# A change to a kernel

A Trainium2 kernel in Tile for eight cores. Each change is traced through the code before it is run; then its result is given, and at the end why.

## The inputs

From the reference program:

~~~python
D_MODEL = 1024
BATCH = 1
SEQ = 1024
DEPTH = 1
CHUNK = 64
D_MIX = D_MODEL
D_POOL = D_MIX // 2
POOL_WINDOWS = (2, 4, 8, 16)
N_POOL_GROUPS = len(POOL_WINDOWS)
POOL_GROUP = D_POOL // N_POOL_GROUPS
D_SGU = D_MIX - D_POOL
SGU_HEADS = 4
SGU_HEAD_DIM = D_SGU // SGU_HEADS
SGU_BLOCK = 128
D_IN = D_POOL + 2 * D_SGU
PEER_HEADS = 8
N_KEYS = 128
N_EXPERTS = N_KEYS * N_KEYS
PEER_TOPK = 16
D_QUERY = 256
D_HALF = D_QUERY // 2
PEER_TOKEN_BLOCK = 128
EPS = 1e-6
kernel_name = "hybrid_pool_sgu_peer_block"
_drawn_inputs = setup_float32
def setup_float32(seed: int = 0) -> dict:
    key = jax.random.key(0)
    ks = jax.random.split(key, 16)
    f32 = jnp.float32
    L, D = DEPTH, D_MODEL
    x = jax.random.normal(ks[0], (BATCH, SEQ, D), f32)
    norm1_g = 1.0 + 0.02 * jax.random.normal(ks[1], (L, D), f32)
    w_in = jax.random.normal(ks[2], (L, D, D_IN), f32) * D ** -0.5
    pool_w = jax.random.normal(ks[3], (L, N_POOL_GROUPS, POOL_GROUP, POOL_GROUP), f32) * POOL_GROUP ** -0.5
    pool_scale = 1.0 + 0.02 * jax.random.normal(ks[4], (L, D_POOL), f32)
    sgu_norm_g = 1.0 + 0.02 * jax.random.normal(ks[5], (L, D_SGU), f32)
    sgu_w = jax.random.normal(ks[6], (L, SGU_HEADS, SGU_BLOCK, SGU_BLOCK), f32) * SGU_BLOCK ** -0.5
    sgu_b = 1.0 + 0.02 * jax.random.normal(ks[7], (L, SGU_HEADS, SGU_BLOCK), f32)
    w_out = jax.random.normal(ks[8], (L, D_MIX, D), f32) * D_MIX ** -0.5
    norm2_g = 1.0 + 0.02 * jax.random.normal(ks[9], (L, D), f32)
    peer_wq = jax.random.normal(ks[10], (L, D, PEER_HEADS * D_QUERY), f32) * D ** -0.5
    peer_keys = jax.random.normal(ks[11], (L, 2, PEER_HEADS, N_KEYS, D_HALF), f32) * D_HALF ** -0.5
    peer_u = jax.random.normal(ks[12], (L, N_EXPERTS, D), f32) * D ** -0.5
    peer_v = jax.random.normal(ks[13], (L, N_EXPERTS, D), f32) * PEER_HEADS ** -0.5
    final_g = 1.0 + 0.02 * jax.random.normal(ks[14], (D,), f32)
    return {"x": x, "norm1_g": norm1_g, "w_in": w_in, "pool_w": pool_w,
            "pool_scale": pool_scale, "sgu_norm_g": sgu_norm_g, "sgu_w": sgu_w,
            "sgu_b": sgu_b, "w_out": w_out, "norm2_g": norm2_g, "peer_wq": peer_wq,
            "peer_keys": peer_keys, "peer_u": peer_u, "peer_v": peer_v,
            "final_g": final_g}
def setup_float32(seed=0):
    import zlib
    import numpy as np
    out = dict(_drawn_inputs(seed))
    spreads = {}
    factors = {'pool_scale': 11.663,
     'sgu_norm_g': 17.765,
     'sgu_b': 16.108,
     'norm2_g': 9.971,
     'final_g': 8.182}
    for name, (base, spread) in spreads.items():
        noise = np.random.default_rng([zlib.crc32(name.encode()), seed]).standard_normal(out[name].shape)
        drawn = base * np.exp(spread * noise) if base else spread * noise
        out[name] = __import__('jax').numpy.asarray(drawn.astype(out[name].dtype))
    for name, factor in factors.items():
        out[name] = (out[name] * factor).astype(out[name].dtype)
    return out
def setup_inputs():
    return {k: jnp.asarray(v).astype(jnp.bfloat16) for k, v in setup_float32(0).items()}
~~~

## The kernel

This version passes the check below. Parts that the changes do not touch are left out, as marked.

~~~python
from contextlib import ExitStack
import numpy as np
import ml_dtypes
import concourse.bass as bass
import concourse.tile as tile
from concourse import mybir
P = 128
ALL = [list(range(8))]
AF = mybir.ActivationFunctionType
OP = mybir.AluOpType
AX = mybir.AxisListType
F32 = mybir.dt.float32
BF = mybir.dt.bfloat16
I32 = mybir.dt.int32
NEG = -3.0e38
WINDOWS = (2, 4, 8, 16)
def input_shard_spec():
    c = ("core_a", "core_b", "hbm")
    return {"peer_wq": (None, None, c), "peer_keys": (None, None, c, None, None)}
def _bands():
    main = np.zeros((8, P, 4, P), np.float32)
    halo = np.zeros((8, 16, 4, 16), np.float32)
    for c in range(8):
        for g, w in enumerate(WINDOWS):
            for t in range(P):
                pos = c * P + t
                n = min(pos + 1, w)
                for s in range(t - n + 1, t + 1):
                    if s >= 0:
                        main[c, s, g, t] += 1.0 / n
                    else:
                        halo[c, 16 + s, g, t] += 1.0 / n
                main[c, t, g, t] -= 1.0
    b = ml_dtypes.bfloat16
    return main.reshape(8, P, 512).astype(b), halo.reshape(8, 16, 64).astype(b)
def kernel(tc: tile.TileContext, ins: dict, outs: list) -> None:
    nc = tc.nc
    out = outs[0]
    b16 = ml_dtypes.bfloat16
    x = ins["x"][0]
    w_in, w_out, wq = ins["w_in"][0], ins["w_out"][0], ins["peer_wq"][0]
    u_tab, v_tab = ins["peer_u"][0], ins["peer_v"][0]
    band_np, halo_np = _bands()
    band_d = nc.inline_tensor(band_np, name="band_c")
    bhalo_d = nc.inline_tensor(halo_np, name="bhalo_c")
    ident_d = nc.inline_tensor(np.eye(P, dtype=np.float32).astype(b16), name="ident_c")
    iota_i_d = nc.inline_tensor(np.tile(np.arange(P, dtype=np.int32), (P, 1)), name="iotai_c")
    TB, GT = 16, 32
    NS = 40
    ND = P - NS
    T2 = 0
    NU = ND - T2
    DD, XO = NU, NU - 64
    HN = ND - 80
    UB = 12
    iota_e_d = nc.inline_tensor(
        np.tile(np.repeat(np.arange(P, dtype=np.float32), TB), (P, 1)).astype(b16), name="iotae_c")
    sel_np = np.zeros((P, 8, P), np.float32)
    for s in range(8):
        for r in range(8):
            for a in range(16):
                sel_np[r * 16 + a, s, s * 16 + a] = 1.0
    sel_d = nc.inline_tensor(sel_np.reshape(P, 8 * P).astype(b16), name="sel_c")
    with (
        tc.sbuf_pool(name="mem", bufs=1) as mem,
        tc.psum_pool(name="ps", bufs=2) as pp,
    ):
        sizes = {F32: 4, I32: 4, BF: 2}
        cursor = {"E1": 152 * 1024, "L1": 168 * 1024, "G": 190 * 1024}
        limit = {"E1": 190 * 1024, "L1": 184 * 1024, "G": 212832}
        def at(off, shape, dt, name):
            return mem.tile(shape, dt, name=name, offset=off)
        def in_(region, shape, dt, name):
            n = int(np.prod(shape[1:])) * sizes[dt]
            off = cursor[region]
            cursor[region] = off + (n + 31) // 32 * 32
            assert cursor[region] <= limit[region], (region, name)
            return mem.tile(shape, dt, name=name, offset=off)
        x_own = in_("E1", [P, 1024], BF, "x_own")
        x_halo = in_("E1", [16, 1024], BF, "x_halo")
        ident = in_("G", [P, P], BF, "ident")
        w_in_s = at(114688, [P, 3, 8, 512], BF, "w_in_s")
        w_in_v = w_in.rearrange("(k p) (c n) -> p c k n", p=P, n=512)
        def load_w_in(c, k, n, eng=nc.sync):
            eng.dma_start(out=w_in_s[:, c, k:k + n, :], in_=w_in_v[:, c, k:k + n, :])
        vecs = in_("G", [24, P], BF, "vecs")
        load_w_in(2, 0, 2)
        load_w_in(2, 2, 2)
        nc.scalar.dma_start(out=ident[:], in_=ident_d[:, :])
        load_w_in(2, 4, 2, nc.scalar)
        nc.scalar.dma_start(out=vecs[0:8, :], in_=ins["norm1_g"][0].rearrange("(a b) -> a b", b=P))
        nc.scalar.dma_start(out=vecs[8:16, :], in_=ins["norm2_g"][0].rearrange("(a b) -> a b", b=P))
        nc.scalar.dma_start(out=vecs[16:20, :], in_=ins["pool_scale"][0].rearrange("(a b) -> a b", b=P))
        nc.scalar.dma_start(out=vecs[20:24, :], in_=ins["sgu_norm_g"][0].rearrange("(a b) -> a b", b=P))
        pid = nc.sync.partition_id()
        nc.sync.dma_start(out=x_own[:], in_=x[bass.ds(pid * P, P), :])
        nc.sync.dma_start(out=x_halo[:], in_=x[bass.ds((pid * P + 1008) % 1024, 16), :])
        load_w_in(2, 6, 2)
        sgu_w = in_("E1", [P, 4, P], BF, "sgu_w")
        nc.sync.dma_start(out=sgu_w[:], in_=ins["sgu_w"][0].rearrange("h (a r) j -> (h a) r j", r=4))
        for k in range(0, 8, 2):
            load_w_in(0, k, 2)
        band = in_("E1", [P, 512], BF, "band")
        bhalo = in_("E1", [P, 64], BF, "bhalo")
        nc.gpsimd.memset(bhalo[:], 0.0)
        nc.sync.dma_start(out=band[:], in_=band_d[bass.ds(pid, 1), :, :].rearrange("a p f -> (a p) f"))
        nc.sync.dma_start(out=bhalo[0:16, :], in_=bhalo_d[bass.ds(pid, 1), :, :].rearrange("a p f -> (a p) f"))
        pool_w = in_("E1", [P, 4, P], BF, "pool_w")
        nc.sync.dma_start(out=pool_w[:], in_=ins["pool_w"][0].rearrange("g c d -> c g d"))
        for k in range(0, 8, 2):
            load_w_in(1, k, 2)
        sgu_b = in_("E1", [P, 512], BF, "sgu_b")
        nc.sync.dma_start(
            out=sgu_b[:], in_=ins["sgu_b"][0].rearrange("h i -> (h i)").unsqueeze(0).to_broadcast([P, 512]))
        w_out_s = at(139264, [P, 8, 1024], BF, "w_out_s")
        w_out_v = w_out.rearrange("(k p) n -> p k n", p=P)
        for n, k, m in ((0, 0, 4), (0, 4, 4), (1, 0, 4), (1, 4, 2), (1, 6, 2)):
            nc.sync.dma_start(out=w_out_s[:, k:k + m, n * 512:(n + 1) * 512],
                              in_=w_out_v[:, k:k + m, n * 512:(n + 1) * 512])
        keys = at(106 * 1024, [P, 2, P], BF, "keys")
        nc.sync.dma_start(out=keys[:], in_=ins["peer_keys"][0, :, 0].rearrange("p k d -> k p d"))
        wq_s = at(96 * 1024, [P, 8, 256], BF, "wq_s")
        nc.sync.dma_start(out=wq_s[:], in_=wq.rearrange("(k p) n -> p k n", p=P))
        xs = in_("E1", [P, 1024], BF, "xs")
        u_v = u_tab.rearrange("(c i p) d -> c p i d", c=8, p=P)[bass.ds(pid, 1)].rearrange("c p i d -> (c p) i d")
        u_rows = u_tab.rearrange("(c e) d -> c e d", c=8)[bass.ds(pid, 1)].rearrange("c e d -> (c e) d")
        u_h = [at(16384 * n, [P, 8, 1024], BF, f"u_s{n}") for n in range(2)]
        iota_i = in_("G", [P, P], I32, "iota_i")
        EARLY = 4
        for i in range(0, EARLY, 2):
            nc.sync.dma_start(out=u_h[0][:, i:i + 2, :], in_=u_v[:, i:i + 2, :])
        nc.sync.dma_start(out=iota_i[:], in_=iota_i_d[:, :])
        nc.sync.dma_start(out=xs[64:P, :], in_=ins["norm2_g"][0].unsqueeze(0).to_broadcast([64, 1024]))
        mhalf = in_("G", [P, 1], F32, "mhalf")
        nc.gpsimd.memset(mhalf[:], -0.5)
        def rstd_of(ms, rows, nm, lo=0, eps=1e-6):
            r = in_("G", [P, 1], F32, nm + "_r")
            nc.gpsimd.tensor_scalar(r[lo:lo + rows, :], ms, eps, None, OP.add)
            nc.gpsimd.tensor_tensor(r[lo:lo + rows, :], r[lo:lo + rows, :], mhalf[lo:lo + rows, :], OP.pow)
            return r[lo:lo + rows, :]
        def keep_warm(n):
            for _ in range(n):
                pw = pp.tile([P, 512], F32, name="pw", tag="g")
                nc.tensor.matmul(pw[:], warm[:, 0:P], warm[:], start=True, stop=True)
        warm = in_("E1", [P, 512], BF, "warm")
        nc.vector.memset(warm[:], 0.0)
        wg = in_("E1", [P, 1], F32, "wg")
        nc.scalar.activation(wg[:], warm[:, 0:1], AF.Gelu_apprx_tanh)
        keep_warm(11)
        pt = pp.tile([P, 1024], BF, name="pt", tag="tr")
        nc.tensor.transpose(pt[:, 0:24], vecs[:], ident[0:24, 0:24])
        vcol = in_("G", [P, 24], F32, "vcol")
        nc.vector.tensor_copy(vcol[:], pt[:, 0:24])
        g1, g2, psc, gsg = vcol[:, 0:8], vcol[:, 8:16], vcol[:, 16:20], vcol[:, 20:24]
# ... lines 155 to 163 left out
        pt = pp.tile([P, 1024], BF, name="pt", tag="tr")
# ... lines 165 to 170 left out
        pt = pp.tile([P, 1024], BF, name="pt", tag="tr")
# ... lines 172 to 177 left out
        pa = pp.tile([P, 512], F32, name="pa", tag="a")
        pv = pp.tile([P, 512], F32, name="pv", tag="b")
        ph = pp.tile([P, 512], F32, name="ph", tag="b")
        pu = pp.tile([P, 512], F32, name="pu", tag="a")
# ... lines 182 to 187 left out
        pt = pp.tile([P, 1024], BF, name="pt", tag="tr")
# ... lines 189 to 202 left out
        pg = pp.tile([P, 512], F32, name="pg", tag="g")
# ... lines 204 to 217 left out
        pd = pp.tile([P, 512], F32, name="pd", tag="a")
# ... lines 219 to 226 left out
        py = pp.tile([P, 512], F32, name="py", tag="b")
# ... lines 228 to 233 left out
        uT = pp.tile([P, 1024], BF, name="pt", tag="tr")
# ... lines 235 to 239 left out
        ph0 = pp.tile([P, 512], F32, name="ph0", tag="a")
        ph1 = pp.tile([P, 512], F32, name="ph1", tag="b")
# ... lines 242 to 254 left out
        pts = [pp.tile([P, 1024], BF, name="pt", tag=tag) for tag in ("tr", "tr", "g")]
# ... lines 256 to 278 left out
        pt = pp.tile([P, 1024], BF, name="pt", tag="tr")
# ... lines 280 to 283 left out
        for p in range(2):
            pt = pp.tile([P, 1024], BF, name="pt", tag="tr")
# ... lines 286 to 290 left out
        for k2 in range(4):
            pk = pp.tile([P, 2, 256], F32, name="pk", tag="a" if k2 % 2 else "b")
# ... lines 293 to 299 left out
        def u_transpose(i):
            pt = pp.tile([P, 1024], BF, name="pt", tag="tr")
            for k in range(8):
                nc.tensor.transpose(pt[:, k * P:(k + 1) * P], u_h[i // 8][:, i % 8, k * P:(k + 1) * P], ident[:])
            eng = nc.scalar.copy if i % 3 else nc.vector.tensor_copy
            eng(uT_s[:, :, i * P:(i + 1) * P], pt[:].rearrange("p (k e) -> p k e", e=P))
# ... lines 306 to 317 left out
        def after_exchange(dst):
            nc.gpsimd.tensor_copy(dst, xall[0:1, 0:dst.shape[1], 0, 0:2])
# ... lines 320 to 334 left out
        for q4 in range(4):
            for i in range(2 + q4, min(EARLY, 3 + q4)):
                u_transpose(i)
            pq = pp.tile([P, 512], F32, name="pq", tag="a" if q4 % 2 else "b")
# ... lines 339 to 396 left out
        for lo, hi, sem in ((0, 2, 1), (2, 3, 4)):
            pt = pp.tile([P, 1024], BF, name="pt", tag="tr")
# ... lines 399 to 406 left out
        PZ = {}
        def u_block(b):
            i, hf = b // 2, b % 2
            pz = PZ[b] = pp.tile([P, 512], F32, name="pz", tag="a" if hf else "b")
            for k in range(8):
                nc.tensor.matmul(pz[:, 0:4 * NU], uT_s[:, k, i * P:(i + 1) * P],
                                 xall[:, hf * 4:hf * 4 + 4, k, 0:NU], start=k == 0, stop=k == 7)
        def u_act(b):
            i, hf = b // 2, b % 2
            nc.scalar.activation(act_h[i // 8][:, i % 8, hf * 4:hf * 4 + 4, :],
                                 PZ[b][:, 0:4 * NU].rearrange("p (r t) -> p r t", t=NU), AF.Gelu_apprx_tanh)
        for b in range(UB):
            u_block(b)
            u_act(b)
        order_stack = ExitStack()
        order_stack.enter_context(tc.manual_schedule())
        tasks, where = [], {}
        def task(name, eng, cost, deps=(), prio=0.0, fn=None, dma=None, need=None):
            tasks.append((prio, len(tasks), name, eng, cost, tuple(deps), fn, dma, need))
            where[name] = eng
        fin_at, clk = {}, dict(PE=0.0, DVE=0.0, ACT=0.0, POOL=0.0, SP=0.0)
        dma_busy = []
        def dma_end(ready, dur):
            for lo, hi in sorted(dma_busy):
                if ready + dur <= lo:
                    break
                ready = max(ready, hi)
            dma_busy.append((ready, ready + dur))
            return ready + dur
        U1 = 4 * NU * 8 * 0.000515
        VS = (32 - UB) * U1 + 6.0
        ST = 9.2
        NG = NS + T2
        ORDER = list(range(NG))
        TGT = {n: 3.0 + k * (VS + 5.5 * ST - 16.0) / NG for k, n in enumerate(ORDER)}
        idx = in_("G", [P, NG], I32, "idx")
        dots = in_("G", [P, NG], F32, "dots")
        act_s = in_("G", [P, NG], F32, "act_s")
        coef = in_("G", [P, NG], BF, "coef")
        ysp = pp.tile([P, 8, 64], F32, name="ysp", tag="tr")
        xr = [at(off * 1024, [P, 1024], BF, f"xr{off}") for off in (160, 180)]
        xq = [in_("G", [P, 1024], BF, "xq0"), in_("G", [P, 1024], BF, "xq1"),
              at(162 * 1024, [P, 1024], BF, "xq2"), at(12 * 1024, [P, 1024], BF, "xq3")]
        for x4 in xq:
            nc.gpsimd.memset(x4[:], 0.0)
        TMP = (184, 186, 188)
        slots = {"u": [(off, 0.0) for off in (14, 174, 176, 178, 184, 186)], "v": [(off, 0.0) for off in (28, 30, 164, 166, 182, 188)]}
        row, retired = {}, set()
        def take(kind, n):
            slots[kind].sort(key=lambda a: a[1])
            off = slots[kind].pop(0)[0]
            row[kind, n] = (at(off * 1024, [P, 1024], BF, f"{kind}r{n}"), off)
            return row[kind, n][0]
        def release(kind, n, when):
            off = row[kind, n][1]
            if off in TMP and when > VS - 14.0:
                retired.add(off)
            else:
                slots[kind].append((off, when))
        def slot_time(kind):
            def need():
                return min((w for _, w in slots[kind]), default=None)
            return need
        def retire_idle():
            for kind in slots:
                for s in list(slots[kind]):
                    if s[0] in TMP:
                        slots[kind].remove(s)
                        retired.add(s[0])
        def tmp_free():
            return 0.0 if len(retired) == 3 else None
        def fetch_x(k):
            if k < NG:
                n = ORDER[k]
                nc.sync.dma_start(out=xq[k % 4][:].rearrange("(q r) d -> q r d", r=32)[:, 0, :],
                                  in_=xs_d[n + XO:n + XO + 1, :].to_broadcast([4, 1024]))
        def gather(kind, n, tab):
            def fn():
                nc.gpsimd.indirect_dma_start(take(kind, n)[:], None, tab,
                                             bass.IndirectOffsetOnAxis(idx[:, n:n + 1], 0))
            return fn
        by_dve = set()
        def spread(k):
            if k < NG:
                nc.vector.stream_shuffle(xr[k % 2][:].bitcast(F32), xq[k % 4][:].bitcast(F32), [0] * 32)
                fetch_x(k + 4)
        def product(k, n):
            def fn():
                ug, x_n = row["u", n][0], xr[k % 2]
                spread(k + 1)
                if clk["ACT"] > clk["DVE"] + 2.5:
                    by_dve.add(n)
                    nc.vector.scalar_tensor_tensor(ug[:], ug[:], 1.0, x_n[:], OP.mult, OP.mult,
                                                   accum_out=dots[:, n:n + 1])
                    return 1.85
                nc.vector.tensor_tensor(ug[:], ug[:], x_n[:], OP.mult)
            return fn
        def total(n):
            def fn():
                e, ug = slice(n, n + 1), row["u", n][0]
                if n not in by_dve:
                    nc.scalar.activation(ug[:], ug[:], AF.Copy, accum_out=dots[:, e])
                nc.scalar.activation(act_s[:, e], dots[:, e], AF.Gelu_apprx_tanh)
                return 0.15 if n in by_dve else 1.2
            return fn
        def weight(n):
            def fn():
                nc.vector.tensor_tensor(coef[:, n:n + 1], act_s[:, n:n + 1], lT[:, 2, DD + n:DD + n + 1], OP.mult)
            return fn
        def combine(n):
            def fn():
                vr, c = row["v", n][0], n - T2
                for k in range(8):
                    nc.tensor.matmul(ysp[:, k, c:c + 1], vr[:, k * P:(k + 1) * P], coef[:, n:n + 1],
                                     start=True, stop=True)
            return fn
        def make_idx():
            nc.vector.scalar_tensor_tensor(idx[:], lT[:, 0, DD:P], 128.0, lT[:, 1, DD:P], OP.mult, OP.add)
            for k in range(4):
                nc.vector.tensor_copy(xq[k][0:1, 0:2], lT[0:1, 0, 0:2])
                fetch_x(k)
        fin_at["gl"], where["gl"] = 2.3, "SP"
        task("idx", "DVE", 0.4, (), -9.0, make_idx)
        task("x0", "DVE", 0.61, ("idx", "h00"), 1.5, lambda: spread(0))
        for k, n in enumerate(ORDER):
            tg = TGT[n]
            task(f"gu{n}", "POOL", 0.96, ("idx",), tg - 5.0, gather("u", n, u_tab), (0.65, 0.8, 1.5),
                 slot_time("u"))
            prev = (f"tk{ORDER[k - 1]}",) if k else ("x0",)
            task(f"tk{n}", "DVE", 1.23, (f"gu{n}",) + prev, tg, product(k, n))
            task(f"ac{n}", "ACT", 1.2, (f"tk{n}",), tg, total(n))
            task(f"cf{n}", "DVE", 0.07, (f"ac{n}", "gl"), -5.0, weight(n))
            if n >= T2:
                task(f"gv{n}", "POOL", 0.96, ("idx",), tg + 0.5, gather("v", n, v_tab), (0.65, 0.8, 1.5),
                     slot_time("v"))
                task(f"d{n}", "PE", 0.205, (f"cf{n}", f"gv{n}"), 50.0, combine(n))
        def load(dst, src):
            def fn():
                nc.sync.dma_start(out=dst, in_=src)
            return fn
        for k, (nm, dst, src, dur) in enumerate(
                [(f"lv{i}", v_s[:, i:i + 2, :], v_v[:, i:i + 2, :], 1.59) for i in (10, 12, 14)]
                + [("lsel", sel[:].rearrange("p a b -> p (a b)"), sel_d[:, :], 0.8),
                   ("lfg", fg[:], ins["final_g"][:].unsqueeze(0).to_broadcast([P, 1024]), 0.8)]):
            task(nm, "SP", 0.4, (f"tk{ORDER[k + 1]}",), 0.0, load(dst, src), (0.9, dur, 1.5))
        for b in range(UB, 32):
            deps = [f"U{b - 1}"] if b > UB else []
            if b - 4 >= UB:
                deps.append(f"A{b - 4}")
            task(f"U{b}", "PE", U1, deps, 1000.0 + b, lambda b=b: u_block(b))
            task(f"A{b}", "ACT", 0.38, (f"U{b}",), -8.0, lambda b=b: u_act(b))
        AB, Gs, PG = {}, {}, {}
        gfree = [0.0, 0.0]
        def g_time():
            return min(gfree) if gfree else None
        def g_time2():
            return max(gfree) if len(gfree) == 2 else None
        def g_pop():
            gfree.remove(min(gfree))
        def hots(g, part):
            def fn():
                if part == 0:
                    base = 144 if g in (1, 3) else 152
                    AB[g] = (at(base * 1024, [P, P, TB], BF, f"A{g}"),
                             at((base + 4) * 1024, [P, P, TB], BF, f"B{g}"))
                m = min(TB, ND - g * TB)
                src = lT[:, part, g * TB:g * TB + m].unsqueeze(1).to_broadcast([P, P, m])
                if part < 2:
                    nc.vector.tensor_tensor(AB[g][part][:, :, 0:m], iota_e[:, :, 0:m], src, OP.is_equal)
                else:
                    A = AB[g][0]
                    nc.vector.tensor_tensor(A[:, :, 0:m], A[:, :, 0:m], src, OP.mult)
            return fn
        def sums(g, q):
            def fn():
                A, B = AB[g]
                c, o = g // 2, g % 2 * TB
                if o == 0 and q == 0:
                    Gs[c] = Gsb[c] if c < 2 else at(96 * 1024, [P, 8, 16, TB + HN], BF, "Gs2")
                g_pop()
                PG[g, q] = pp.tile([P, 4, P], F32, name="pgm", tag="g")
                for t in range(4):
                    nc.tensor.matmul(PG[g, q][:, t, :], B[:, :, q * 4 + t], A[:, :, q * 4 + t],
                                     start=True, stop=True)
            return fn
        def sums_out(g, q):
            def fn():
                o = g % 2 * TB + q * 4
                nc.scalar.copy(Gs[g // 2][:].rearrange("p s i t -> p (s i) t")[:, :, o:o + 4],
                               PG[g, q][:].rearrange("p t f -> p f t"))
                gfree.append(clk["ACT"] + 1.0)
            return fn
        QS = (4,) * 5 + (HN // 4,)
        G_AT = (3.0, 6.5, 13.0, 17.0, VS + 8.0, VS + 18.0)
        user = {}
        for g in range(6):
            buf = 144 if g in (1, 3) else 152
            wait = [f"so{user[buf]},{q}" for q in range(4)] if buf in user else []
            user[buf] = g
            cost = 0.07 + 1.07 * min(TB, ND - g * TB) / TB
            task(f"h{g}0", "DVE", cost, wait, G_AT[g], hots(g, 0))
            task(f"h{g}1", "DVE", cost, [f"h{g}0"], G_AT[g] + 0.1, hots(g, 1))
            task(f"h{g}2", "DVE", cost, [f"h{g}1", "gl"], G_AT[g] + 0.2, hots(g, 2))
            for q in range(QS[g]):
                deps = [f"h{g}2", f"h{g}1"] + ([f"s{g},{q - 1}"] if q else [])
                if g in (4, 5):
                    deps.append("send0")
                task(f"s{g},{q}", "PE", 0.266, deps, 10.0 + g, sums(g, q), None, g_time)
                task(f"so{g},{q}", "ACT", 0.48, [f"s{g},{q}"], -3.0, sums_out(g, q))
        block = {"cc": cc, "sems": sems}
        def send_gates(c):
            def fn():
                ccn, sem = block["cc"], block["sems"][(2, 3, 0)[c]]
                inc = ccn.remote_dma_broadcast_einops(
                    Gr[c][:].rearrange("p r i t -> p r (i t)"), Gs[c][:].rearrange("p s i t -> p s (i t)"),
                    remote_sem=sem, rearrange="R p S f -> S p R f")
                ccn.wait_inc(sem, inc, acquire=[Gr[c][:]])
            return fn
        for c in range(3):
            deps = [f"so{g},{q}" for g in (2 * c, 2 * c + 1) for q in range(QS[g])]
            if c == 2:
                deps.append("swap")
            task(f"send{c}", "POOL", 0.06, deps, -6.0, send_gates(c), (0.9, 2.92 if c < 2 else 2.2, 0.5))
        late = {}
        def swap():
            cc_stack.close()
            Gr.append(at(32 * 1024, [P, 8, 16, TB + HN], BF, "Gr2"))
# ... lines 634 to 644 left out
            slots["v"] += [(46, now)]
        task("swap", "POOL", 0.3, ["A31", "send0", "send1"], -7.0, swap)
        W, Y, YS = {}, {}, {}
        FIRST = (0, 16, 32, 48, 80, 64)
        CUT = (slice(0, 512), slice(512, 768), slice(768, 1024))
        def weigh(s, n):
            def fn():
                m = HN if s == 4 else 16
                if n == 0:
                    W[s] = at((144 + 4 * (s % 2)) * 1024, [P, 16, 8, m], BF, f"W{s}")
                c, o = FIRST[s] // GT, FIRST[s] % GT
                isl = slice(n * 8, (n + 1) * 8)
                nc.vector.tensor_tensor(
                    W[s][:, isl, :, :], act_h[n][:, :, :, FIRST[s]:FIRST[s] + m],
                    Gr[c][:, :, isl, o:o + m].rearrange("p r i t -> p i r t"), OP.mult)
            return fn
        def wrow(s, i):
            return W[s][:, i].rearrange("p r t -> p (r t)")
        def v_block(s, qd):
            def fn():
                if s == 4:
                    if qd == 0:
                        Y[s] = [pp.tile([P, 4, 8 * HN], F32, name=f"yh{n}", tag="ab"[n]) for n in range(2)]
                    for k in (2 * qd, 2 * qd + 1):
                        for i in range(16):
                            nc.tensor.matmul(Y[s][k // 4][:, k % 4, :], v_s[:, i, k * P:(k + 1) * P], wrow(s, i),
                                             start=i == 0, stop=i == 15)
                    return
                if qd == 0:
                    Y[s] = [pp.tile([P, 512], F32, name="y0", tag="a"), pp.tile([P, 512], F32, name="y1", tag="b")]
                if (s, qd) == (5, 6):
                    Y[s].append(pp.tile([P, 512], F32, name="y2", tag="b"))
                if s < 5:
                    work = [(i, n) for i in range(qd * 4, qd * 4 + 4) for n in range(2)]
                else:
                    work = [(i, max(qd // 2 - 1, 0)) for i in
                            (range(qd * 4, qd * 4 + 4) if qd < 4 else range(qd % 2 * 8, qd % 2 * 8 + 8))]
                for i, n in work:
                    sl = CUT[n] if s == 5 else slice(n * 512, (n + 1) * 512)
                    nc.tensor.matmul(Y[s][n][:, 0:sl.stop - sl.start], wrow(s, i), v_s[:, i, sl],
                                     start=i == 0, stop=i == 15)
            return fn
        def y_out(s, n):
            def fn():
                if s == 4:
                    if n == 0:
                        YS[s] = at(186 * 1024, [P, 8, 8, HN], BF, "Ys4")
                    nc.scalar.copy(
                        YS[s][:, :, n * 4:n * 4 + 4, :].rearrange("p r k t -> p k r t"),
                        Y[s][n][:].rearrange("p k (r t) -> p k r t", t=HN))
                    return
                if n == 0:
                    YS[s] = at((186 + 2 * (s % 2)) * 1024, [P, 1024], BF, f"Ys{s}")
                sl = CUT[n] if s == 5 else slice(n * 512, (n + 1) * 512)
                nc.scalar.copy(YS[s][:, sl], Y[s][n][:, 0:sl.stop - sl.start])
            return fn
        def send_y(s, n=None):
            def fn():
                ccn = block["cc"]
                if n is None:
                    dst, src, sem = late["Yr"][s][:], YS[s][:], block["sems"][1 + s]
                else:
                    dst, src = late["Yr5"][n][:], YS[5][:, CUT[n]]
                    sem = block["sems"][(6, 11, 13)[n]]
                how = "R (S a) d -> S (R a) d"
                if s == 4:
                    src, how = src.rearrange("p r k t -> p r (k t)"), "R p S f -> S p R f"
                inc = ccn.remote_dma_broadcast_einops(dst, src, remote_sem=sem, rearrange=how)
                ccn.wait_inc(sem, inc, acquire=[dst])
            return fn
        for s in range(6):
            if True:
                for n in range(2):
                    deps = [f"send{s // 2}", f"A{15 if n == 0 and UB < 16 else 31}" if n or UB < 16 else "A16"]
                    if s >= 2:
                        deps.append(f"V{s - 2},3")
                    else:
                        deps += [f"so3,{q}" for q in range(4)]
                    if n:
                        deps.append(f"w{s}0")
                    task(f"w{s}{n}", "DVE", 0.07 + 0.54 * HN / 16 if s == 4 else 0.61, deps, VS + (s if s < 5 else 4.5) * ST - (12.0 if s == 4 else 7.0) + 3 * n, weigh(s, n))
            for qd in range(8 if s == 5 else 4):
                deps = ["U31" if (s, qd) == (0, 0) else f"V{s},{qd - 1}" if qd else f"V{s - 1},3"]
                if True:
                    deps.append(f"w{s}0")
                    if qd >= 2 or s == 4:
                        deps.append(f"w{s}1")
                if qd == 0 and s >= 2:
                    deps += [f"yo{s - 2},0", f"yo{s - 2},1"]
                task(f"V{s},{qd}", "PE", 32 * 8 * HN * 0.000515 if s == 4 else 1.054 if s == 5 else 2.107, deps, 2000.0 + s * 4 + qd, v_block(s, qd))
            for n in range(2 + s // 5):
                deps = [f"V{s},{3 if s < 4 else n * 2 + 1 if s == 4 else n * 2 + 3}"] + ([f"sy{s - 2}"] if s >= 2 else [])
                task(f"yo{s},{n}", "ACT", 0.3 if s == 4 else 0.48 if s < 5 or n == 0 else 0.27, deps, -4.0 + n * 0.1, y_out(s, n), None, tmp_free)
            if s < 5:
                task(f"sy{s}", "POOL", 0.06, [f"yo{s},0", f"yo{s},1", "swap"], -6.0, send_y(s), (0.9, 0.37 if s == 4 else 0.73, 0.5))
            else:
                for n in range(3):
                    task(f"sy5{n}", "POOL", 0.06, [f"yo5,{n}"], -6.0, send_y(5, n), (0.9, 0.18 if n else 0.37, 0.5))
        F = {}
        ROWS = {0: slice(0, 32), 1: slice(32, 64), 2: slice(64, 128)}
        LAST = slice(64, 96)
        def q_mats(q):
            def fn():
                if q == 2:
                    f0 = pp.tile([P, 1024], BF, name="pt", tag="tr")
                    for k in range(8):
                        nc.tensor.transpose(f0[:, k * P:(k + 1) * P], F["yT"][:, k, :], ident[:])
                    F[q] = (f0[:, 0:512], f0[:, 512:1024])
                    return
                for _ in range(2):
                    g_pop()
                F[q] = tuple(pp.tile([P, 512], F32, name=f"f{n}", tag="g") for n in range(2))
                for e in (2 * q, 2 * q + 1):
                    for n, f in enumerate(F[q]):
                        nc.tensor.matmul(f[:], sel[:, e, :], late["Yr"][e][:, n * 512:(n + 1) * 512],
                                         start=e == 2 * q, stop=e == 2 * q + 1)
            return fn
        def p_split(n):
            def fn():
                if n == 0:
                    F["hi"] = at(156 * 1024, [P, 1024], BF, "h_hi")
                    nc.scalar.copy(F["hi"][:], h_s[:])
                else:
                    F["lo"] = at(158 * 1024, [P, 1024], BF, "h_lo")
                    nc.vector.tensor_tensor(F["lo"][:], h_s[:], F["hi"][:], OP.subtract)
            return fn
        def p_start(n):
            def fn():
                if n == 0:
                    for _ in range(2):
                        g_pop()
                    F[5] = tuple(pp.tile([P, 512], F32, name=f"f{m}", tag="gga"[m])[:, 0:c.stop - c.start]
                                 for m, c in enumerate(CUT))
                for part in ("hi", "lo"):
                    nc.tensor.matmul(F[5][n], ident[:], F[part][:, CUT[n]], start=part == "hi", stop=False)
            return fn
        def p_mats(n):
            def fn():
                nc.tensor.matmul(F[5][n], sel[:, 4, :], late["Yr5"][n][:], start=False, stop=True)
            return fn
        def p_square(n):
            def fn():
                if n == 0:
                    F["fs", 5] = in_("G", [P, 3], F32, "fs5")
                    F["fj", 5] = at(184 * 1024, [P, 1024], BF, "fj5")
                sl = CUT[n]
                nc.scalar.activation(F["fj", 5][LAST, sl], F[5][n][LAST, :], AF.Square, scale=1.0 / 32,
                                     accum_out=F["fs", 5][LAST, n:n + 1])
            return fn
        def p_gain(n):
            def fn():
                if n == 0:
                    F["hg"] = at(152 * 1024, [P, 1024], F32, "hg")
                sl = CUT[n]
                nc.vector.tensor_tensor(F["hg"][LAST, sl], F[5][n][LAST, :], fg[LAST, sl], OP.mult)
            return fn
        def p_scale(n):
            def fn():
                if n == 0:
                    F["fin"] = at(144 * 1024, [P, 1024], BF, "fin5")
                    nc.vector.tensor_scalar(F["fin"][LAST, 0:640], F["hg"][LAST, 0:640], F["r3", 5], None, OP.mult)
                else:
                    nc.scalar.activation(F["fin"][LAST, 640:1024], F["hg"][LAST, 640:1024], AF.Copy,
                                         scale=F["r3", 5])
            return fn
        def p_share():
            sem = block["sems"][12]
            inc = block["cc"].remote_dma_broadcast_einops(
                late["fall"][64:80, :, :], F["fin"][64:80, :], remote_sem=sem, repeat="R p f -> S p R f")
            block["cc"].wait_inc(sem, inc, acquire=[late["fall"][64:80, :, :]])
        def p_store():
            nc.sync.dma_start(out=out[0].rearrange("(r p) d -> p r d", r=8)[64:80, :, :],
                              in_=late["fall"][64:80, :, :])
        def y_turn(part):
            def fn():
                if part == 0:
                    F["yT"] = at(146 * 1024, [P, 8, P], BF, "yT")
                    nc.vector.memset(F["yT"][:], 0.0)
                else:
                    nc.vector.tensor_copy(F["yT"][:, :, ND:P], ysp[:, :, 0:NS])
            return fn
        def y_sum():
            with nc.allow_low_precision("rounded as the other tokens' sums"):
                nc.vector.tensor_reduce(F["yT"][:, :, 80:ND],
                                        late["Yr"][4].rearrange("p r (k t) -> p k t r", t=HN), AX.X, OP.add)
        def q_add(q, n):
            def fn():
                rows, sl = ROWS[q], slice(n * 512, (n + 1) * 512)
                nc.vector.tensor_tensor(h_s[rows, sl], F[q][n][rows, :], h_s[rows, sl], OP.add)
                if q < 2:
                    gfree.append(clk["DVE"] + 0.8)
            return fn
        def q_square(q, n):
            def fn():
                rows, sl = ROWS[q], slice(n * 512, (n + 1) * 512)
                if n == 0:
                    F["fs", q] = in_("G", [P, 2], F32, f"fs{q}")
                    F["fj", q] = at(184 * 1024, [P, 1024], BF, f"fj{q}")
                nc.scalar.activation(F["fj", q][rows, sl], h_s[rows, sl], AF.Square, scale=1.0 / 32,
                                     accum_out=F["fs", q][rows, n:n + 1])
            return fn
        def q_eps(q):
            def fn():
                rows = ROWS.get(q, LAST)
                F["ft", q] = in_("G", [P, 1], F32, f"ft{q}")
                nc.vector.tensor_scalar(F["ft", q][rows, :], F["fs", q][rows, 0:1], 1e-6, None, OP.add)
            return fn
        def p_eps(n):
            def fn():
                if n == 0:
                    F["ft", 5] = in_("G", [P, 1], F32, "ft5")
                nc.gpsimd.tensor_scalar(F["ft", 5][LAST, :], F["fs", 5][LAST, n:n + 1],
                                        F["ft", 5][LAST, :] if n else 1e-6, None, OP.add)
            return fn
        def q_rstd(q):
            def fn():
                rows = ROWS.get(q, LAST)
                n = 2 if q == 5 else 1
                F["r3", q] = rstd_of(F["fs", q][rows, n:n + 1], rows.stop - rows.start, f"nf{q}", lo=rows.start,
                                     eps=F["ft", q][rows, :])
            return fn
        def q_scale(q):
            def fn():
                rows = ROWS[q]
                nc.vector.scalar_tensor_tensor(fin[rows, :], h_s[rows, :], F["r3", q], fg[rows, :],
                                               OP.mult, OP.mult)
            return fn
        PUB = {0: ROWS[0], 1: ROWS[1], 2: slice(80, 96), 3: slice(96, 128)}
        def q_share(q):
            def fn():
                rows, sem = PUB[q], block["sems"][7 + q]
                inc = block["cc"].remote_dma_broadcast_einops(
                    late["fall"][rows, :, :], fin[rows, :], remote_sem=sem, repeat="R p f -> S p R f")
                block["cc"].wait_inc(sem, inc, acquire=[late["fall"][rows, :, :]])
            return fn
        def q_store(q):
            def fn():
                rows = PUB[q]
                eng = nc.scalar if q == 3 else nc.sync
                eng.dma_start(out=out[0].rearrange("(r p) d -> p r d", r=8)[rows, :, :],
                              in_=late["fall"][rows, :, :])
            return fn
        for q in range(3):
            tq = VS + ST * (2 * q + 2 if q < 2 else 4.5) + 4
            if q == 2:
                task("yz", "DVE", 0.6, ["V2,3"], tq, y_turn(0))
                task("ys", "DVE", 0.65, ["yz", "sy4"], 60.0, y_sum)
                task("yt", "DVE", 0.4, ["yz"] + [f"d{n}" for n in range(T2, NG)], 60.0, y_turn(1))
                task("fm2", "PE", 0.53, ["ys", "yt"], 60.0, q_mats(2))
            else:
                task(f"fm{q}", "PE", 1.06, [f"sy{2 * q}", f"sy{2 * q + 1}"], 60.0, q_mats(q), None, g_time2)
            for n in range(2):
                task(f"fa{q}{n}", "DVE", 0.61, [f"fm{q}"], tq, q_add(q, n))
                task(f"fq{q}{n}", "ACT", 0.62, [f"fa{q}{n}"] + ([f"fq{q}0"] if n else []), tq, q_square(q, n), None,
                     tmp_free)
            task(f"fe{q}", "DVE", 0.08, [f"fq{q}0"], tq, q_eps(q))
            task(f"fr{q}", "POOL", 0.75, [f"fq{q}1", f"fe{q}"], -5.0, q_rstd(q))
            task(f"fo{q}", "DVE", 1.2, [f"fr{q}"], tq, q_scale(q))
            for r in (2, 3) if q == 2 else (q,):
                m = 0.5 if r == 2 else 1.0
                task(f"fb{r}", "POOL", 0.06, [f"fo{q}", "swap" if q else f"gv{NG - 1}"], -5.0, q_share(r),
                     (0.9, 1.46 * m, 0.5))
                task(f"fx{r}", "SP", 0.4, [f"fb{r}"] + (["fx2"] if r == 3 else []), 0.0, q_store(r),
                     (0.9, 1.57 * m, 1.5))
        task("ps0", "ACT", 0.95, ["w50", "w51"] + [f"so5,{q}" for q in range(QS[5])], 500.0, p_split(0))
        task("ps1", "DVE", 1.2, ["ps0"], 500.0, p_split(1))
        for n in range(3):
            task(f"pm{n}", "PE", 0.27 if n else 0.53, ["ps1", "V5,7"] + (["pm0"] if n else []), 60.0 + n,
                 p_start(n), None, None if n else g_time2)
        for n in range(3):
            m = 0.5 if n else 1.0
            task(f"pl{n}", "PE", 0.27 * m, [f"pm{n}", f"sy5{n}"], 59.0, p_mats(n))
            task(f"pq{n}", "ACT", 0.1 + 0.52 * m, [f"pl{n}"], 60.0, p_square(n), None, tmp_free)
            task(f"pg{n}", "DVE", 0.07 + 0.54 * m, [f"pl{n}", f"pq{n}"], 60.0, p_gain(n))
            if n < 2:
                task(f"pe{n}", "POOL", 0.3, [f"pq{n}"] + (["pe0"] if n else []), 0.0, p_eps(n))
        task("pr", "POOL", 0.75, ["pq2", "pe1"], 60.0, q_rstd(5))
        task("po0", "DVE", 0.45, ["pr", "pg0", "pg1", "pg2", "V4,3"], 60.0, p_scale(0))
        task("po1", "ACT", 0.45, ["pr", "po0"], 60.0, p_scale(1))
        task("pb", "POOL", 0.06, ["po0", "po1"], 60.0, p_share, (0.9, 0.73, 1.2))
        task("px", "SP", 0.4, ["pb"], 60.0, p_store, (0.9, 0.8, 1.5))
        left = sorted(tasks)
        while left:
            best = None
            for eng in clk:
                opts = []
                for t in left:
                    if t[3] != eng or any(d not in fin_at for d in t[5]):
                        continue
                    start = clk[eng]
                    for d in t[5]:
                        same = where[d] == eng
                        slack = 0.07 if same else 0.2
                        if eng == "PE" and not same:
                            slack = {"d": 3.0, "s": 2.0, "f": 0.6}.get(t[2][0], 0.3)
                            if t[2][0] == "d" and int(t[2][1:]) >= NG - 8:
                                slack = 1.5
                        start = max(start, fin_at[d] + slack)
                    if t[8]:
                        when = t[8]()
                        if when is None:
                            continue
                        start = max(start, when)
                    opts.append((start, t))
                if opts:
                    lo = min(o[0] for o in opts)
                    pick = next(o for o in opts if o[0] <= lo + 0.08)
                    if best is None or pick[0] < best[0]:
                        best = pick
            assert best, [t[2] for t in left]
            start, t = best
            left.remove(t)
            eng = t[3]
            clk[eng] = start + t[4]
            cost = t[6]()
            if cost:
                clk[eng] = start + cost
            done = clk[eng]
            if t[7]:
                pre, dur, post = t[7]
                done = dma_end(done + pre, dur) + post
            fin_at[t[2]] = done
            if t[2][:2] == "ac":
                release("u", int(t[2][2:]), done)
            if t[2][0] == "d":
                release("v", int(t[2][1:]), done)
        cc_stack.close()
        order_stack.close()
~~~

## The check

Each version is built for the chip and then run in the instruction-level simulator with its race detector on. The run must end, and the outputs must be finite and agree with the reference within bounds. A version can fail by a data race, a semaphore race, a deadlock, NaN or inf, wrong values, a read of memory that it has not written, or a refusal by the build. The simulator fills memory that was never written with NaN and refuses most reads of bytes that still belong to an earlier tile. Tile gives a tile its slot at its first write; tiles of one tag take their slots in the order in which the code first writes them, while other ready work may be reordered; a deadlock over slots is found when the kernel is built.

## Change 1, to the kernel above

~~~diff
--- before.py
+++ after.py
@@ -46,7 +46,7 @@
     ident_d = nc.inline_tensor(np.eye(P, dtype=np.float32).astype(b16), name="ident_c")
     iota_i_d = nc.inline_tensor(np.tile(np.arange(P, dtype=np.int32), (P, 1)), name="iotai_c")
     TB, GT = 16, 32
-    NS = 40
+    NS = 36
     ND = P - NS
     T2 = 0
     NU = ND - T2
~~~

### Trace

1. One hunk: `NS = 40` becomes `NS = 36`. Derived: ND = NU = DD 88 → 92, XO 24 → 28, HN 8 → 12, NG 40 → 36, `QS[5]` 2 → 3, U1 1.450 → 1.516, VS 35.0 → 36.3. Touched, among others: `pz`, `act_h`, `idx`, `dots`, `act_s`, `coef`, `Gs2`, `Gr2`, `W4`, `Y[4]`, `Ys4`, `yT`, `ysp`, the task list and its times.

2. PSUM. `pz[:, 0:4 * NU]` is 368 fp32 columns, 1472 bytes. `Y[4]` is `[P, 4, 8 * HN]` = 4·96·4 = 1536 bytes. The Trainium skill's PSUM page gives a bank 2048 bytes per partition, so both stay in one bank. `ysp[:, :, 0:NS]` reads columns 0–35; `combine` writes c = 0, 17, 35. The written and read columns agree.

3. Sparse indices. `lT[:, 0, DD:P]` is 92:128, 36 wide, equal to NG. `fetch_x` reads row n + XO: n = 0 gives 28, n = 18 gives 46, n = 35 gives 63. Token 92 + n minus 64 is the same number. `DD + n` ends at 127. These close.

4. Gates. For g = 5, m = min(16, 92 − 80) = 12; q = 0, 1, 2 covers columns 0–11. `sums_out` has o = 16, 20, 24, ending at 28 = TB + HN. Does a wait name a missing `so5,3`? Waits use `range(4)` only for earlier users of a buffer; buffer 152 goes 0, 2, 4, 5, and group 4 has four parts. `send2` and `ps0` use `QS`. `weigh(4)` reads 16:28 of `Gr2`. Closed.

5. SBUF growth. `Gs2` is 128·28·2 = 7168 bytes at 96K, ending at 103K. `Ys4` is 64·12·2 = 1536 bytes at 186K, inside its 2 KiB. `Gr2` ends at 39K; its neighbours are in the left-out part of swap. `act_h` has its allocation left out. Neither is decided here. The `idx` group rounds to the same bytes as before (144 → 160, 72 → 96).

6. `W4`: `at((144 + 4 * (s % 2)) * 1024, [P, 16, 8, m], BF, ...)` with s = 4, m = 12: 16·8·12·2 = 3072 bytes, 144K to 147K. With m = 8 it was 2048 bytes, ending at exactly 146K. Who starts at 146K? `F["yT"] = at(146 * 1024, [P, 8, P], BF, "yT")`, 2048 bytes, 146K to 148K. The two now share 146K–147K.

7. Are their lives apart? `W4` lives from `w40` to the last matmul of `V4,3`. `yT` lives from the memset in `yz` to `fm2`. `fm2` needs `ys`, which needs `sy4`, then `yo4`, then `V4,3`. So `yT` cannot end before `W4` is needed; while the two share these bytes, only `yz` emitted after `V4,3` is sure to separate them. `yz` depends on `["V2,3"]` alone, as `w40` does too.

8. Emission. At the end of `V2,3` both are ready. `w40` has priority VS + 24.8, `yz` VS + 45.4, so `w40` comes first. `V3` then holds PE about 8.4 µs, and `V4` needs about 6.3 µs more (32·96·0.000515 = 1.58 per part). The list scheduler takes `yz` at any DVE start that beats other work by more than 0.08. In some 14 µs DVE has two `w4` and two `w5` tasks and the remaining products, so a gap before `V4,3` is expected.

9. Consequence. The memset of `yT` needs bytes of live `W4`, whose release waits for `V4` matmuls emitted later in the fixed order under `tc.manual_schedule()`. Remaining DVE work such as `cf` stands behind the memset, while `d` matmuls on PE before `V4` may await it. In emission order the slot request precedes the accesses that would free it. The reverse order, `yz` before `w40`, also closes a cycle: `w40` waits for `yT`'s release at `fm2`, and `fm2` waits for `V4` through `sy4`.

10. Other users there: `W5` starts at 148K, and `fin5` at 144K waits for `V4,3`. Neither adds a fault.

11. Weighing: the 1 KiB overlap of `W4` and `yT` is certain by bytes, and their lifetimes cross on the expected schedule. A slot cycle at the build is the first failure to expect; a read refused for belonging to another tile is the lesser alternative.

Verdict before the run: it deadlocks (chance of passing: 7 in 100).

### Result

The version deadlocked.

~~~text
concourse.bass_interp.DeadlockException: Deadlock detected!
Tile W4_2073 (needed by I-2074, InstTensorTensor from kernel.py::657) is waiting for a slot of tag 'offset=147456 bytes=3072 bufs=1 align_bytes=32' of pool 'mem' (bufs=1); live tiles on the bytes of that tag's free slots: yT_2021.
If tiles on the same bytes must be live at the same time, give one of them other bytes, for example with offset= or a larger ring window.
Core 0, ins I-2098, InstTensorTensor from kernel.py::514 deadlocked waiting for instruction I-2074, InstTensorTensor from kernel.py::657 to start in instruction I-2098
Core 0, ins I-2099, InstTensorTensor from kernel.py::657 deadlocked waiting for instruction I-2098, InstTensorTensor from kernel.py::514 to start in instruction I-2099
Core 0, ins I-2102, InstTensorScalarPtr from kernel.py::850 deadlocked waiting for instruction I-2099, InstTensorTensor from kernel.py::657 to start in instruction I-2102
Core 0, ins I-2107, InstStreamShuffle from kernel.py::491 deadlocked waiting for instruction I-2102, InstTensorScalarPtr from kernel.py::850 to start in instruction I-2107
Core 0, ins I-2108, InstTensorTensor from kernel.py::502 deadlocked waiting for instruction I-2107, InstStreamShuffle from kernel.py::491 to start in instruction I-2108
Core 0, ins I-2110, InstTensorScalarPtr from kernel.py::138 deadlocked waiting for instruction I-2102, InstTensorScalarPtr from kernel.py::850 to complete in instruction I-2110
Core 0, ins I-2111, InstTensorTensor from kernel.py::139 deadlocked waiting for instruction I-2110, InstTensorScalarPtr from kernel.py::138 to complete in instruction I-2111
Core 0, ins I-2120, InstActivation from kernel.py::508 deadlocked waiting for instruction I-2108, InstTensorTensor from kernel.py::502 to complete in instruction I-2120
Core 0, ins I-2121, InstActivation from kernel.py::509 deadlocked waiting for instruction I-2120, InstActivation from kernel.py::508 to complete in instruction I-2121
[cut]
~~~

## Trying a fix

Steps 6, 7 and 9 found it. `W4_2073`, 3072 bytes at 147456, reaches 147K; live `yT_2021` starts at 146K. Step 9's reverse order occurred, with `yz` before `w40`. `yz` must follow `V4,3`, the last reader of `W4`; `ys` follows it anyway through `sy4`.

~~~diff
--- before.py
+++ after.py
@@ -888,5 +888,5 @@
             tq = VS + ST * (2 * q + 2 if q < 2 else 4.5) + 4
             if q == 2:
-                task("yz", "DVE", 0.6, ["V2,3"], tq, y_turn(0))
+                task("yz", "DVE", 0.6, ["V4,3"], tq, y_turn(0))
                 task("ys", "DVE", 0.65, ["yz", "sy4"], 60.0, y_sum)
                 task("yt", "DVE", 0.4, ["yz"] + [f"d{n}" for n in range(T2, NG)], 60.0, y_turn(1))
~~~

With `yz` after `V4,3`, `W4` is written and read in the emitted order before the memset of `yT`, so the memset waits only for earlier matmuls. No task that leads to `V4,3` needs `yz`, `ys` or `yt`, and no bytes are added. `fin5` ends at 146K and `W5` starts at 148K. The remaining risk is in left-out lines: neighbours of the larger `Gr2`, `Gs2` and `act_h`, or a fixed 88 or 40. Passing is likely. Chance of passing: 80 in 100.

The patched version passed the check.

The run confirms that placing `yz` after `V4,3` cures the deadlock for the check; the patched version was not run on a chip. `NS = 36` stays. The "must" in the cause holds only while the two tiles share bytes: giving `yT` or `W4` other free bytes would serve too. The patch gives up any overlap of the memset with the `V3` and `V4` matmuls.

## Why change 1 failed

The deciding rule comes from the message: tiles on the same bytes must not need to be live at the same time. Here the release of `yT` needs `fm2`, which lies behind `V4`, so a first write of `W4` that comes after the first write of `yT` can never get its bytes. Before the change no order between the two was needed, since `W4` ended exactly where `yT` starts. That `yz` came first probably follows from `w40` also needing `send2`; the exact schedule times are not printed.

On a chip. The build stops while the instructions are being ordered, so no program exists and nothing reaches a chip.

The trace in hindsight. Steps 6 and 7 decided it: the 1024-byte overlap, and the chain from `fm2` back through `sy4` to `V4`. The patched version shows that `yz` emitted after `V4,3` separates the two lives; it does not test the "only" in step 7.

Step 7 is false in "`yz` depends on `["V2,3"]` alone, as `w40` does too": `w40` also lists `send2` and `A15`.

Step 8 is false in "At the end of `V2,3` both are ready", since `V2,3` does not suffice for `w40`, and in "so `w40` comes first": the message shows `yT` live and `W4` waiting.

Step 9's leading branch, with the memset waiting on `W4`, did not occur; its last sentence is the actual case.

Step 5 left `Gr2` and `act_h` to left-out lines; the patched version passes with both at their larger size, so neither hid a second fault that the check finds.

To carry over. When a size constant changes, recompute in bytes every tile at a fixed offset whose shape uses it, and compare its end with the next fixed offset. Where two now overlap, check whether releasing either needs the other, in both emission orders, listing every dependency of both writers.
